# A change to a kernel

A Trainium2 kernel in raw Bass. Each change is traced through the code before it is run; then its result is given, and at the end why.

## The inputs

From the reference program:

~~~python
D_MODEL = 1024
BATCH = 1
SEQ = 512
DEPTH = 2
N_MIXERS = 2
N_SSM_LAYERS = (DEPTH + 1) // 2
N_ATTN_LAYERS = DEPTH // 2
SSM_EXPAND = 2
D_INNER = SSM_EXPAND * D_MODEL
SSM_HEAD_DIM = 64
SSM_HEADS = D_INNER // SSM_HEAD_DIM
SSM_GROUPS = 8
SSM_STATE = 128
SSM_CONV = 4
SSM_CHUNK = 128
SSM_CONV_DIM = D_INNER + 2 * SSM_GROUPS * SSM_STATE
SSM_IN_DIM = 2 * D_INNER + 2 * SSM_GROUPS * SSM_STATE + SSM_HEADS
ATTN_HEAD_DIM = 64
ATTN_HEADS = D_MODEL // (2 * ATTN_HEAD_DIM)
ATTN_V_DIM = 2 * ATTN_HEAD_DIM
Q_BLOCK = 128
D_FF = 2816
FFN_CONV = 3
RMS_EPS = 1e-6
kernel_name = "hybrid_ssd_diffattn_convffn"
_drawn_inputs = setup_inputs
def setup_inputs(seed: int = 0) -> dict:
    key = jax.random.key(seed)
    ks = jax.random.split(key, 24)
    f32 = jnp.float32
    def nrm(k, shape, scale):
        return jax.random.normal(k, shape, f32) * scale
    NS, NA = N_SSM_LAYERS, N_ATTN_LAYERS
    dt0 = jnp.exp(jax.random.uniform(ks[4], (NS, SSM_HEADS), f32, math.log(1e-3), math.log(1e-1)))
    return {
        "x": nrm(ks[0], (BATCH, SEQ, D_MODEL), 1.0),
        "ssm_w_in": nrm(ks[1], (NS, D_MODEL, SSM_IN_DIM), D_MODEL ** -0.5),
        "ssm_conv_w": nrm(ks[2], (NS, SSM_CONV, SSM_CONV_DIM), SSM_CONV ** -0.5),
        "ssm_conv_b": nrm(ks[3], (NS, SSM_CONV_DIM), 0.02),
        "ssm_dt_bias": dt0 + jnp.log(-jnp.expm1(-dt0)),
        "ssm_A_log": jnp.log(jax.random.uniform(ks[5], (NS, SSM_HEADS), f32, 1.0, 16.0)),
        "ssm_D": 1.0 + nrm(ks[6], (NS, SSM_HEADS), 0.1),
        "ssm_norm_g": 1.0 + nrm(ks[7], (NS, D_INNER), 0.1),
        "ssm_w_out": nrm(ks[8], (NS, D_INNER, D_MODEL), D_INNER ** -0.5),
        "attn_w_qkv": nrm(ks[9], (NA, D_MODEL, 3 * D_MODEL), D_MODEL ** -0.5),
        "attn_lambda_q1": nrm(ks[10], (NA, ATTN_HEAD_DIM), 0.1),
        "attn_lambda_k1": nrm(ks[11], (NA, ATTN_HEAD_DIM), 0.1),
        "attn_lambda_q2": nrm(ks[12], (NA, ATTN_HEAD_DIM), 0.1),
        "attn_lambda_k2": nrm(ks[13], (NA, ATTN_HEAD_DIM), 0.1),
        "attn_subln_g": 1.0 + nrm(ks[14], (NA, ATTN_V_DIM), 0.1),
        "attn_w_out": nrm(ks[15], (NA, D_MODEL, D_MODEL), D_MODEL ** -0.5),
        "norm_mix_pre": 1.0 + nrm(ks[16], (DEPTH, D_MODEL), 0.1),
        "norm_mix_post": 1.0 + nrm(ks[17], (DEPTH, D_MODEL), 0.1),
        "norm_ffn_pre": 1.0 + nrm(ks[18], (DEPTH, D_MODEL), 0.1),
        "norm_ffn_post": 1.0 + nrm(ks[19], (DEPTH, D_MODEL), 0.1),
        "ffn_w_up": nrm(ks[20], (DEPTH, D_MODEL, 2 * D_FF), D_MODEL ** -0.5),
        "ffn_conv_w": nrm(ks[21], (DEPTH, FFN_CONV, 2 * D_FF), FFN_CONV ** -0.5),
        "ffn_conv_b": nrm(ks[22], (DEPTH, 2 * D_FF), 0.02),
        "ffn_w_down": nrm(ks[23], (DEPTH, D_FF, D_MODEL), D_FF ** -0.5),
    }
def setup_inputs(seed=0):
    import zlib
    import numpy as np
    out = dict(_drawn_inputs(seed))
    spreads = {}
    factors = {}
    for name, (base, spread) in spreads.items():
        noise = np.random.default_rng([zlib.crc32(name.encode()), seed]).standard_normal(out[name].shape)
        drawn = base * np.exp(spread * noise) if base else spread * noise
        out[name] = __import__('jax').numpy.asarray(drawn.astype(out[name].dtype))
    for name, factor in factors.items():
        out[name] = (out[name] * factor).astype(out[name].dtype)
    return out
~~~

## The kernel

This version passes the check below. Parts that the changes do not touch are left out, as marked.

~~~python
import math
from contextlib import ExitStack, contextmanager
import numpy as np
import concourse.bass as bass
from concourse import mybir
F32 = mybir.dt.float32
F32R = mybir.dt.float32r
ALU = mybir.AluOpType
ACT = mybir.ActivationFunctionType
AX = mybir.AxisListType
P = 128
S = 512
NB = S // P
D = 1024
KC = D // P
# ... lines 16 to 19 left out
SSM_T, FFN_T = 4, 3
# ... lines 21 to 30 left out
SSMW = 4 * (SSM_T + 1) + 4
# ... lines 32 to 39 left out
        self.units, self.chunks, self.width, self.kind, self.prev = units, chunks, width, kind, prev
        self.U0 = prev.U0 + prev.units if prev else 0
        self.Q0 = prev.Q0 + prev.chunks if prev else 0
        self.before = {"in": 0, "out": 0}
# ... lines 44 to 46 left out
def phases():
    made, prev = [], None
    for units, chunks, width, kind in (
            (1 + 6 * NG, 1 + 6 * NG, KC * P, "in"), (2 * KC, KC, KC * P, "out"),
            (2 * FC, 2 * FC, KC * P, "in"), (2 * KC, KC, UW, "out"),
            (3 * NH, 3 * NH, KC * P, "in"), (KC, KC, KC * P, "out"),
            (2 * FC, 2 * FC, KC * P, "in"), (2 * KC, KC, UW, "out")):
# ... lines 54 to 56 left out
class Chain:
    def __init__(self, sem):
        self.sem, self.n, self.dyn = sem, 0, 0
    def __call__(self, ins):
        ins.then_inc(self.sem, 1)
# ... lines 62 to 66 left out
        first = self.n
# ... lines 68 to 72 left out
def trunk(nc, x_in, w_mix, w_sout, w_up0, w_dn0, w_qkv, w_aout, w_up1, w_dn1, params, lam_in, out):
    ctx = ExitStack()
    with ctx:
        MIX, SOUT, UP0, DN0, QKV, AOUT, UP1, DN1 = PH = phases()
        dram_of = dict(zip(PH, (w_mix, w_sout, w_up0, w_dn0, w_qkv, w_aout, w_up1, w_dn1)))
        def sb(name, shape, dt=F32, scope=ctx):
            return scope.enter_context(nc.sbuf_tensor(name, shape, dt))
        def sem(name):
# ... lines 81 to 86 stand in the diff
        lam_v = sb("lam_v", [P, 4 * DH])
        lam_p = sb("lam_p", [P, 2 * DH])
        lam_s = sb("lam_s", [P, 8])
        gsub = sb("gsub", [P, 1])
        slopes = sb("slopes", [P, NH])
        eps = sb("eps", [P, 1])
        ident = sb("ident", [P, P])
        ones = sb("ones", [P, P])
        mean_col = sb("mean_col", [P, 3])
# ... lines 96 to 99 left out
        diag_hi, diag_lo = sb("diag_hi", [P, NB, P], F32R), sb("diag_lo", [P, NB, P], F32R)
        ones_r = sb("ones_r", [P, P], F32R)
        r_pre = sb("r_pre", [P, S])
        ssq = sb("ssq", [P, S])
        sq = sb("sq", [P, 2, S])
        hn_lo = sb("hn_lo", [P, KC, S], F32R)
# ... lines 106 to 111 stand in the diff
            y_lo = sb("y_lo", [P, YC, S], F32R, scope=ssm)
            with ExitStack() as lap:
                acs_bc = sb("acs_bc", [P, HG, S], scope=lap)
                sb("early_hi", [P, HG, S], scope=lap)
                xc = sb("xc", [P, 2, S], scope=lap)
                bT = sb("bT", [P, S], scope=lap)
                cT = sb("cT", [P, S], scope=lap)
                ug_s = sb("ug_s", [P, SSM_T - 1 + S], scope=lap)
                cv_s = sb("cv_s", [P, S], scope=lap)
                btok = sb("btok", [P, NB, P], scope=lap)
                xdd = sb("xdd", [P, NB, HG, HD], scope=lap)
            y_hi = sb("y_hi", [P, YC, S], F32R, scope=ssm)
            sb("gap", [P, 1024], scope=ssm)
            with ExitStack() as lap:
                d_v = sb("d_v", [HS, S], scope=lap)
                d_e = sb("d_e", [HS, S], scope=lap)
                d_z = sb("d_z", [HS, S], scope=lap)
# ... lines 129 to 132 left out
                last_row = sb("last_row", [P, P], scope=lap)
# ... lines 134 to 143 left out
            nacs = sb("nacs", [P, NB, HS], scope=ssm)
            acs_tok = sb("acs_tok", [P, NB, HS], scope=ssm)
            wdec = sb("wdec", [P, NB, HS], scope=ssm)
            acs_g = sb("acs_g", [P, NB, HG], scope=ssm)
            ecs_bc = sb("ecs_bc", [P, HG, S], scope=ssm)
        with ExitStack() as ffn:
# ... lines 150 to 155 stand in the diff
            hb = sb("hb", [P, S], scope=ffn)
            fx_hi, fx_lo = sb("fx_hi", [P, 2, KC * P], F32R, scope=ffn), sb("fx_lo", [P, 2, KC * P], F32R, scope=ffn)
        with ExitStack() as att:
            o_hi = sb("o_hi", [P, NH, S], F32R, scope=att)
            o_lo = sb("o_lo", [P, NH, S], F32R, scope=att)
            qT = sb("qT", [P, 2, S], scope=att)
            kT = sb("kT", [P, 2, S], scope=att)
            vT = sb("vT", [P, 2, S], scope=att)
            vtok = sb("vtok", [P, 2, NB, P], scope=att)
            dist_i = sb("dist_i", [P, S], mybir.dt.int32, scope=att)
            dist = sb("dist", [P, S], scope=att)
            sc = sb("sc", [P, 2, 2, S], scope=att)
            pr = sb("pr", [P, 2, 2, S], scope=att)
            at = sb("at", [P, NB, S], scope=att)
            aT = sb("aT", [P, NB, S], scope=att)
            ob = sb("ob", [P, S], scope=att)
            osq = sb("osq", [P, S], scope=att)
            on = sb("on", [P, S], scope=att)
# ... lines 174 to 179 stand in the diff
        b_x = ctx.enter_context(nc.psum_tensor("b_x", [P, 2, S], F32))
        b_cb = ctx.enter_context(nc.psum_tensor("b_cb", [P, S], F32))
        b_y = ctx.enter_context(nc.psum_tensor("b_y", [P, 2, S], F32))
        scores_in = (b_x, b_y)
# ... lines 184 to 197 stand in the diff
        scaled, x_new, x_new_pool = sem("scaled"), sem("x_new"), sem("x_new_pool")
        hnhi_ready, hnlo_ready = sem("hnhi_ready"), sem("hnlo_ready")
        conv_ready = sem("conv_ready")
        dtv_ready, dtv_back, dt_ready, dt_back = (
            sem("dtv_ready"), sem("dtv_back"), sem("dt_ready"), sem("dt_back"))
        dt_in, dt_exp, al_exp, acs_ready, ecs_ready = (
            sem("dt_in"), sem("dt_exp"), sem("al_exp"), sem("acs_ready"), sem("ecs_ready"))
        dtr_ready, tok_ready, tot_ready, dec_in, dec_exp = (
            sem("dtr_ready"), sem("tok_ready"), sem("tot_ready"), sem("dec_in"), sem("dec_exp"))
        silu_ready = sem("silu_ready")
        trb_ready, trx_ready, cb_ready, st_ready, y_ready = (
            sem("trb_ready"), sem("trx_ready"), sem("cb_ready"), sem("st_ready"), sem("y_ready"))
        btok_ready, skip_ready, col_ready, seg_ready, seg_exp = (
            sem("btok_ready"), sem("skip_ready"), sem("col_ready"), sem("seg_ready"), sem("seg_exp"))
        xw_ready, cbm_ready, prev_ready, m_ready, cs_ready = (
            sem("xw_ready"), sem("cbm_ready"), sem("prev_ready"), sem("m_ready"), sem("cs_ready"))
        y_gated, ysq_ready, ysq_added, y_normed = (
            sem("y_gated"), sem("ysq_ready"), sem("ysq_added"), sem("y_normed"))
        yhi_ready, ylo_ready = sem("yhi_ready"), sem("ylo_ready")
        table_in = sem("table_in")
        gate_ready, hb_ready, hhi_ready, hlo_ready = (
            sem("gate_ready"), sem("hb_ready"), sem("hhi_ready"), sem("hlo_ready"))
        s_ready, s_taken, mx_ready, p_ready, a_ready, tr_ready, tr_copied = (
            sem("s_ready"), sem("s_taken"), sem("mx_ready"), sem("p_ready"),
            sem("a_ready"), sem("tr_ready"), sem("tr_copied"))
        pv_ready, ob_ready, on_ready, ohi_ready, olo_ready = (
            sem("pv_ready"), sem("ob_ready"), sem("on_ready"), sem("ohi_ready"), sem("olo_ready"))
        lam_dots, lam_exps, dist_made = sem("lam_dots"), sem("lam_exps"), sem("dist_made")
        ch = Chain(dve_done)
        N_CONST = 19
        MIX_CHAIN = 4 * (SSM_T - 1) + 10
        ATT_CHAIN = 2 * (4 * 3 + 4)
        order = ["pre0", "group"] + ["post1", "pre1", "post2", "pre2", "head"] + ["post3", "pre3", "post4"]
        norm_no, n = {}, 0
        for name in order:
# ... lines 233 to 238 stand in the diff
        def col(c):
            return par[:, bass.ds(c, 1)]
        WIDE = (UP0, QKV, UP1)
        def slot_of(ph, j):
            return (ph.U0 + j) % 2
        def halves_of(ph, j, first=False):
# ... lines 245 to 250 stand in the diff
            return w_hi[:, slot, 0:ph.width], w_lo[:, slot, 0:ph.width]
        def acc_of(ph, j):
            return bank[(ph.Q0 + j) % 2]
        def first_acc(ph, j):
            return (b_x if j >= 2 else b_y)[:, j % 2, :] if ph in WIDE else acc_of(ph, j)
        def aout_acc(j):
            return b_x[:, j - 2, :] if j in (2, 3) else acc_of(AOUT, j)
        def up_acc(ph, j, first=False):
# ... lines 259 to 265 stand in the diff
            sp.dma_start(raw[:, slot, 0:ph.width], dram_of[ph][j]).then_inc(raw_in[slot], 16)
# ... lines 267 to 284 stand in the diff
            pool.wait_ge(hi_made, ph.U0 + j + 1)
            nc.gpsimd.tensor_tensor(lo, raw[:, slot_of(ph, rep), 0:ph.width], hi.bitcast(F32),
# ... lines 287 to 295 stand in the diff
                k = PH.index(ph) + 1
                if k < len(PH):
                    split(eng, PH[k], j - ph.units, j - ph.units)
            else:
                split(eng, ph, j, j if rep is None else rep)
        def wait_bank(pe, ph, j):
# ... lines 302 to 304 left out
            elif ph is QKV and isinstance(j, int) and j in (4, 5):
                pe.wait_ge(evac["out"], pv.before["out"] + pv.chunks - 5 + j)
            elif isinstance(j, int) and j < 2:
                if pv is not None:
# ... lines 309 to 317 left out
        def product(acc, slot, c, hi, lo, first, last, weights=None):
# ... lines 319 to 323 left out
        def in_unit(pe, ph, j, rep):
            pe.wait_ge(lo_made, ph.U0 + j + 1)
            if ph in (UP0, UP1):
                wait_up_bank(pe, ph, j)
                acc = up_acc(ph, rep)
            else:
                wait_bank(pe, ph, j)
                acc = acc_of(ph, rep)
# ... lines 332 to 335 left out
        def norm_stat(squares, mean):
# ... lines 337 to 339 left out
            last.then_inc(stat_ready, 1)
        def norm_root(act, n):
            act.wait_ge(stat_ready, n + 1)
            nc.scalar.activation(root[:], b_norm[:, 0:NB], ACT.Sqrt, bias=eps[:]).then_inc(root_ready, 1)
        def norm_diag(dve, n, split=False):
            def on_diagonal(dst, r):
                return nc.vector.tensor_tensor(dst[:], ident[:].unsqueeze(1).to_broadcast([P, NB, P]),
                                               r.unsqueeze(2).to_broadcast([P, NB, P]), ALU.mult)
            dve.wait_ge(root_ready, n + 1)
            if not (isinstance(n, int) and n < 1):
                dve.wait_ge(diag_ready, n)
                dve.wait_ge(bc_ready, n)
            if not split:
                nc.vector.reciprocal(rcol[:], root[:]).then_inc(diag_ready, 1)
                return
            ch(nc.vector.reciprocal(rcol[:], root[:]))
            dve.wait_ge(dve_done, ch.value())
            ch(nc.vector.tensor_copy(rcol_hi[:], rcol[:]))
            dve.wait_ge(dve_done, ch.value())
            ch(nc.vector.tensor_tensor(rcol_lo[:], rcol[:], rcol_hi[:].bitcast(F32), ALU.subtract))
            ch(on_diagonal(diag_hi, rcol_hi[:].bitcast(F32)))
            dve.wait_ge(dve_done, ch.value())
            on_diagonal(diag_lo, rcol_lo[:].bitcast(F32)).then_inc(diag_ready, 1)
        def norm_bcast(pe, n, split=False):
# ... lines 364 to 376 left out
        def square(act, n, m, rep, src):
            if isinstance(m, int) and m < 2:
                if n and m == 0:
                    act.wait_ge(sq_added, (KC - 1) * n)
                elif n:
                    act.wait_ge(stat_ready, norm_before(n) + 1)
            else:
                act.wait_ge(sq_added, (KC - 1) * n + m - 1)
            return nc.scalar.activation(sq[:, rep % 2, :], src, ACT.Square)
        def add_square(pool, name, m, rep):
            n = sum_no[name]
            if isinstance(m, int) and m == KC - 1:
                return
            if isinstance(m, int) and m == 0:
                if n:
                    pool.wait_ge(stat_ready, norm_before(n) + 1)
            else:
                pool.wait_ge(sq_added, (KC - 1) * n + m)
            pool.wait_ge(sq_ready, KC * n + m + 1)
            if isinstance(m, int) and m == 0:
                nc.gpsimd.tensor_copy(ssq[:], sq[:, 0, :]).then_inc(sq_added, 1)
            else:
# ... lines 399 to 410 stand in the diff
        GAINS = {0: (None, (0, 0)), 1: ((0, 1), (0, 2)), 2: ((0, 3), (1, 0)), 3: ((1, 1), (1, 2)), 4: ((1, 3), None)}
        POOL_ADDS = {b: () for b in range(1, 4)}
        POOL_ADDS[4] = (1, 3, 5, 6)
        def wait_x(eng, b, m):
            by_pool = m in POOL_ADDS[b]
            n = sum(len(POOL_ADDS[k]) if by_pool else KC - len(POOL_ADDS[k]) for k in range(1, b))
            n += sum((k in POOL_ADDS[b]) == by_pool for k in range(m + 1))
# ... lines 418 to 428 stand in the diff
                wide_start(pe, b, nxt)
                return
            for j in range(2):
                pe.wait_ge(lo_made, nxt.U0 + j + 1)
            for c in range(KC):
                if c == KC - 1:
                    sum_stat(pe, f"pre{b}")
                pe.wait_ge(hnlo_ready, KC * b + c + 1)
                for j in range(2):
                    last = product(acc_of(nxt, j), slot_of(nxt, j), c, hn_hi[:, c, :], hn_lo[:, c, :],
# ... lines 439 to 441 left out
            norm_bcast(pe, norm_no[f"pre{b}"])
        def wide_start(pe, b, nxt):
            def chunk(j, c):
                return product(first_acc(nxt, j), 0, c, hn_hi[:, c, :], hn_lo[:, c, :], c == 0, c == KC - 1,
                               halves_of(nxt, j, True))
            pe.wait_ge(hnhi_ready, KC * b + 1)
            for j in range(4):
                pe.wait_ge(lo_made, nxt.U0 + j + 1)
                wh, wl = halves_of(nxt, j, True)
                nc.tensor.matmul(first_acc(nxt, j), wh[:, 0:P], hn_hi[:, 0, :], start=True, stop=False)
                nc.tensor.matmul(first_acc(nxt, j), wl[:, 0:P], hn_hi[:, 0, :], start=False, stop=False)
            pe.wait_ge(hnlo_ready, KC * b + 1)
            for j in range(4):
                nc.tensor.matmul(first_acc(nxt, j), halves_of(nxt, j, True)[0][:, 0:P], hn_lo[:, 0, :],
                                 start=False, stop=False)
            for c in range(1, KC - 2):
                pe.wait_ge(hnlo_ready, KC * b + c + 1)
                for j in range(4):
                    chunk(j, c)
            for n, j in enumerate((2, 3, 0, 1)):
                for c in (KC - 2, KC - 1):
# ... lines 463 to 478 stand in the diff
                if b:
                    wait_x(act, b, m)
                else:
# ... lines 482 to 488 stand in the diff
            else:
                norm_root(act, norm_no[f"pre{b}"])
                split_hi(act, nxt, 2, 2)
            act.wait_ge(bc_ready, norm_no[f"pre{b}"] + 1)
            nc.scalar.activation(r_pre[:], b_norm[:], ACT.Copy).then_inc(rpre_copied, 1)
        def boundary_pool(pool, b, nxt=None):
            def add(m):
                pool.wait_ge(scaled, sum(len(POOL_ADDS[k]) for k in range(1, b)) + POOL_ADDS[b].index(m) + 1)
                nc.gpsimd.tensor_tensor(x[:, m, :], x[:, m, :], mbuf[:, m, :], ALU.add).then_inc(x_new_pool, 1)
# ... lines 498 to 504 stand in the diff
        def boundary_dve(dve, b, nxt=None):
            def lo(m):
                dve.wait_ge(hnhi_ready, KC * b + m + 1)
                nc.vector.scalar_tensor_tensor(hn_lo[:, m, :], x[:, m, :], gain(*GAINS[b][1], m),
                                               hn_hi[:, m, :].bitcast(F32), ALU.mult, ALU.subtract
# ... lines 510 to 517 stand in the diff
                                                     b_norm[:], ALU.mult, ALU.mult)
                if m in POOL_ADDS[b]:
                    ins.then_inc(scaled, 1)
                else:
                    ch(ins)
                    made[m] = ch.value()
            made = {}
            if b:
                scale(0)
            for m in range(KC):
                if b and 1 < m and m + 1 < KC:
                    scale(m + 1)
                if b and m not in POOL_ADDS[b]:
                    dve.wait_ge(dve_done, made[m])
                    nc.vector.tensor_tensor(x[:, m, :], x[:, m, :], mbuf[:, m, :], ALU.add).then_inc(x_new, 1)
                if b and m == 0:
                    scale(1)
                if m and GAINS[b][1] is not None:
                    lo(m - 1)
                if b and m == 1:
                    scale(2)
            if GAINS[b][1] is not None:
                lo(KC - 1)
                if b:
                    split_lo_dve(dve, nxt, 4)
                norm_diag(dve, norm_no[f"pre{b}"])
                if not b:
                    split_lo_dve(dve, nxt, 2)
                dve.wait_ge(rpre_copied, b + 1)
        def out_halves_pe(pe, ph, i, hi, lo, tiles, ready=None, mid=None):
            for q in range(4):
                half, s = divmod(q, 2)
                pe.wait_ge(lo_made, ph.U0 + 4 * i + q + 1)
# ... lines 551 to 563 left out
        def sout_start(pe):
            def part(u, ks):
                m = u % 4
                for k in ks:
                    pe.wait_ge(ylo_ready, Y_ORDER.index(k) + 1)
# ... lines 569 to 571 left out
            def begin(u):
                pe.wait_ge(lo_made, SOUT.U0 + u + 1)
# ... lines 574 to 595 left out
            norm_bcast(pe, norm_no["group"] + NG - 1, split=True)
# ... lines 597 to 601 left out
                part(u, range(KC, YC)).then_inc(unit_done, 1)
        def out_chunk_act(act, ph, m, rep, b, units_before):
            act.wait_ge(unit_done, ph.U0 + units_before)
            if ph is SOUT and isinstance(m, int) and m < 4:
                acc = sout_acc(m)
            elif ph is AOUT and isinstance(m, int) and m < 4:
# ... lines 608 to 614 stand in the diff
                ahead(split, eng, ph, 4 * i + 2, 2)
            ahead(split, eng, ph, 4 * i + 3, 3)
# ... lines 617 to 625 stand in the diff
                chunk(2 * i + 1, 1, 4 * i + 4)
        def out_wholes(eng, ph, i, split, chunk, last=False):
# ... lines 628 to 636 stand in the diff
                chunk(2 * i + 1, 1, 2 * i + 2)
        def out_phase(eng, ph, body, split, chunk):
            n = KC // 2
            if ph is SOUT:
                for m in range(4):
                    ahead(split, eng, SOUT, 6 + m, m % 2)
                    chunk(m, m % 2, 5 + m)
                body(eng, ph, 2, split, chunk)
            elif ph is AOUT:
                ahead(split, eng, AOUT, 4, 4)
                chunk(0, 0, 1)
                ahead(split, eng, AOUT, 5, 5)
                for m in range(1, 4):
                    chunk(m, m % 2, m + 1)
                body(eng, ph, 2, split, chunk)
            else:
                body(eng, ph, 0, split, chunk)
                with eng.Fori(1, n - 1) as i:
                    body(eng, ph, i, split, chunk)
            body(eng, ph, n - 1, split, chunk, True)
        def out_phase_act(act, ph, body, b, nxt=None):
            nc.scalar.activation(spare[:], eps[:], ACT.Sqrt).then_inc(table_in, 1)
            act.wait_ge(table_in, b)
            out_phase(act, ph, body, split_hi, lambda m, rep, u: out_chunk_act(act, ph, m, rep, b, u))
            boundary_act(act, b, nxt)
        def out_phase_pool(pool, ph, body, b, nxt=None):
            def no_split(eng, ph, j, rep):
                return
            out_phase(pool, ph, body, no_split, lambda m, rep, u: add_square(pool, f"post{b}", m, rep))
            boundary_pool(pool, b, nxt)
        def out_phase_dve(dve, ph, b, nxt=None, first=2):
            dve.wait_ge(lo_made, ph.U0 + first)
            if first % 2:
                split_lo_dve(dve, ph, first)
            with dve.Fori((first + 1) // 2, ph.units // 2) as i:
# ... lines 672 to 678 stand in the diff
            dve.wait_ge(unit_done, ph.U0 + j + (3 if first and j < 2 else 1))
            if not (isinstance(n_conv, int) and n_conv == 0):
                dve.wait_ge(conv_ready, n_conv)
            acc = up_acc(ph, rep, first) if ph in (UP0, UP1) else acc_of(ph, rep)[:]
            nc.vector.tensor_tensor(ug[:, taps - 1:taps - 1 + S], acc[:], r_pre[:],
                                    ALU.mult).then_inc(evac["in"], 1)
            dve.wait_ge(evac["in"], ph.before["in"] + j + 1)
            ch(nc.vector.tensor_scalar(dst, ug[:, taps - 1:taps - 1 + S], col(wcol + taps - 1), col(wcol + taps),
                                       ALU.mult, ALU.add))
            if mid is not None:
                mid()
            for t in range(taps - 1):
                dve.wait_ge(dve_done, ch.value())
                ins = nc.vector.scalar_tensor_tensor(dst, ug[:, t:t + S], col(wcol + t), dst, ALU.mult, ALU.add)
# ... lines 693 to 717 left out
        def turn_pe(pe, g, first=False):
# ... lines 719 to 739 left out
        def mix_pe(pe, g, first=False):
# ... lines 741 to 777 left out
        def segments(act, g, first=False):
# ... lines 779 to 787 left out
        def squares_act(act, g):
            for jj in range(2):
                act.wait_ge(y_gated, 2 * g - 1 + jj)
                nc.scalar.activation(yt[:, jj, :], y_at(2 * g - 2 + jj), ACT.Square).then_inc(ysq_ready, 1)
        def take_btok(act, g, first=False):
# ... lines 793 to 796 left out
        def mix_act(act, g, first=False, last=False):
# ... lines 798 to 837 left out
            for jj in range(2):
                nc.scalar.activation(yt[:, jj, :], xc[:, jj, :], ACT.Copy,
                                     scale=col(SSM0 + SSMW * g + 4 * (SSM_T + 1) + jj)).then_inc(skip_ready, 1)
# ... lines 841 to 849 left out
            nc.scalar.activation(m_t[:], m_t[:], ACT.Exp, scale=-1.0).then_inc(seg_exp, 1)
# ... lines 851 to 855 left out
        def add_y_squares(pool, g):
            pool.wait_ge(ysq_ready, 2 * g)
            nc.gpsimd.tensor_tensor(yt[:, 0, :], yt[:, 0, :], yt[:, 1, :], ALU.add).then_inc(ysq_added, 1)
        def mix_pool(pool, g, first=False):
# ... lines 860 to 874 left out
        def y_gate_dve(dve, g):
# ... lines 876 to 880 left out
            for jj in range(2):
                dve.wait_ge(dve_done, ch.value() - 1 + jj)
                nc.vector.tensor_tensor(y_at(2 * g - 2 + jj), yt[:, jj, :], zs[:, jj, :], ALU.mult).then_inc(y_gated, 1)
        def y_norm_dve(dve, g):
            dve.wait_ge(bc_ready, norm_no["group"] + g)
# ... lines 886 to 892 left out
        def dt_dve(dve):
            def step(ins):
                ch(ins)
                dve.wait_ge(dve_done, ch.value())
# ... lines 897 to 909 left out
            nc.vector.scalar_tensor_tensor(dt_tok[:].rearrange("p c h -> p (c h)"), t_p[:], 2.0, t_v[:],
                                           ALU.mult, ALU.add).then_inc(dt_ready, 1)
        def acs_dve(dve):
# ... lines 913 to 915 left out
            dve.wait_ge(dve_done, ch.value())
# ... lines 917 to 920 left out
        def prev_dve(dve, g):
# ... lines 922 to 926 left out
            for c in range(1, NB - 1):
                dve.wait_ge(dve_done, ch.value())
# ... lines 929 to 931 left out
                dve.wait_ge(dve_done, ch.value())
# ... lines 933 to 941 left out
        def mix_dve(dve, g, first=False, last=False):
# ... lines 943 to 957 left out
            if first:
# ... lines 959 to 961 left out
                nc.vector.tensor_copy(acs_tok[:].rearrange("p c h -> p (c h)"),
                                      b_cb[:, 0:NB * HS]).then_inc(tok_ready, 1)
                dve.wait_ge(tok_ready, 1)
                nc.vector.tensor_copy(acs_g[:], acs_tok[:, :, 0:HG]).then_inc(col_ready, 1)
                dve.wait_ge(dve_done, ch.value())
# ... lines 967 to 972 left out
            nc.vector.tensor_tensor(zs[:, 0, :], acc_of(MIX, 5)[:], r_pre[:], ALU.mult).then_inc(evac["in"], 1)
            if first:
                dve.wait_ge(tot_ready, 1)
                nc.vector.tensor_tensor(wdec[:].rearrange("p c h -> p (c h)"), b_cb[:, 0:NB * HS],
                                        nacs[:].rearrange("p c h -> p (c h)"), ALU.add).then_inc(dec_in, 1)
            ahead(split_lo_dve, dve, MIX, 7 + 6 * g, 7)
            if first:
                dve.wait_ge(dec_exp, 1)
                ch(nc.vector.tensor_tensor(wdec[:], wdec[:], dt_tok[:], ALU.mult))
                dve.wait_ge(dve_done, ch.value())
# ... lines 983 to 985 left out
            nc.vector.tensor_tensor(zs[:, 1, :], acc_of(MIX, 6)[:], r_pre[:], ALU.mult).then_inc(evac["in"], 1)
# ... lines 987 to 1013 left out
        def y_split_dve(dve, ks):
            for k in ks:
                dve.wait_ge(yhi_ready, Y_ORDER.index(k) + 1)
# ... lines 1017 to 1052 left out
        def ffn_pool(pool, dn):
            pool.wait_ge(lo_made, dn.U0 + 2)
        def ffn_dve(dve, up, layer):
# ... lines 1056 to 1060 left out
            def pair(m, rep, gate=None, up_half=None, first=False):
                def lo(j, r):
                    return None if j is None else lambda: ahead(split_lo_dve, dve, up, j, j if isinstance(j, int) else r)
# ... lines 1064 to 1082 left out
            dve.wait_ge(dve_done, ch.value())
# ... lines 1084 to 1095 left out
        def aout_step(pe, j, c):
            if c == 0:
                pe.wait_ge(lo_made, AOUT.U0 + j + 1)
# ... lines 1099 to 1107 left out
        def att_pe(pe, h, b):
# ... lines 1109 to 1146 left out
            if one:
                pe.wait_ge(evac["in"], QKV.before["in"] + 3 * h + (1 if starting else 0))
# ... lines 1149 to 1186 left out
        def att_act(act, h, b):
# ... lines 1188 to 1230 left out
            if two:
                act.wait_ge(pv_ready, h - 1)
                nc.scalar.activation(ob[:], b_pv[:], ACT.Copy)
                nc.scalar.activation(osq[:], b_pv[:], ACT.Square).then_inc(ob_ready, 1)
# ... lines 1235 to 1246 left out
        def att_dve(dve, h, b):
# ... lines 1248 to 1251 left out
            def take(j, dst):
                u = 3 * h + j
                first = isinstance(u, int) and u < 4
                dve.wait_ge(unit_done, QKV.U0 + u + (3 if first and u < 2 else 1))
                acc = first_acc(QKV, u) if first else acc_of(QKV, rep + j)
# ... lines 1257 to 1262 left out
            def biased(i):
# ... lines 1264 to 1267 left out
                nc.vector.scalar_tensor_tensor(
                    sc[:, sl, :, 0:keys], dist[:, S - keys:S].unsqueeze(1).to_broadcast([P, 2, keys]),
                    slopes[:, bass.ds(h - 1, 1)], scores_in[sl][:, :, 0:keys], ALU.mult, ALU.add).then_inc(s_taken, 1)
# ... lines 1271 to 1273 left out
            def combine(i):
# ... lines 1275 to 1281 left out
                dve.wait_ge(dve_done, ch.value())
                ch(nc.vector.tensor_scalar(cf[:, sl, 1:2], cf[:, sl, 1:2], lam_s[:, 4:5], None, ALU.mult))
                ch(nc.vector.tensor_scalar(at[:, i, 0:keys], pr[:, sl, 0, 0:keys], cf[:, sl, 0:1], None, ALU.mult))
                dve.wait_ge(dve_done, ch.value())
                nc.vector.scalar_tensor_tensor(at[:, i, 0:keys], pr[:, sl, 1, 0:keys], cf[:, sl, 1:2],
                                               at[:, i, 0:keys], ALU.mult, ALU.add).then_inc(a_ready, 1)
            if proj:
                take(0, qT)
            if isinstance(h, int) and h == 1:
# ... lines 1291 to 1293 left out
                dve.wait_ge(dve_done, ch.value())
                ch(nc.vector.tensor_scalar(lam_s[:, 4:5], lam_s[:, 4:5], -LAMBDA_INIT, None, ALU.add))
                dve.wait_ge(dve_done, ch.value())
# ... lines 1297 to 1312 left out
            if two:
                dve.wait_ge(bc_ready, norm_no["head"] + h - 1)
# ... lines 1315 to 1323 left out
        def att_rounds(eng, part, chained=None, plain=2):
# ... lines 1325 to 1338 left out
        def _(sp):
            load_unit(sp, MIX, 0, 0)
            sp.dma_start(par[:], params).then_inc(par_in, 16)
            load_unit(sp, MIX, 1, 1)
            for m in range(KC):
                sp.dma_start(x[:, m, :], x_in[:, m, :]).then_inc(x_in_s[m], 16)
            sp.dma_start(lam_v[:], lam_in.partition_broadcast(P)).then_inc(lam_in_s, 16)
            def group(g, first=False):
                for c in range(6):
                    if c == 4 and first:
                        load_unit(sp, MIX, 1 + c, 1 + c)
                        sp.wait_ge(acs_ready, 1)
                        sp.dma_start(scratch[0], d_acs[:]).then_inc(acs_out, 16)
                        sp.wait_ge(ecs_ready, 1)
                        sp.dma_start(scratch[1], d_z[:]).then_inc(ecs_out, 16)
                    if c == 5 and first:
                        load_unit(sp, MIX, 1 + c, 1 + c)
                        sp.wait_ge(acs_out, 16)
                        sp.dma_start(acs_bc[:], scratch[0, 0:HG, :].partition_broadcast(P)).then_inc(acs_in, 16)
                        sp.wait_ge(ecs_out, 16)
                        sp.dma_start(ecs_bc[:], scratch[1, 0:HG, :].partition_broadcast(P)).then_inc(ecs_in, 16)
                    if c == 5 and not first:
                        sp.wait_ge(prev_ready, g)
                        sp.wait_ge(cs_ready, g)
                        rows = scratch[1, bass.ds(HG * g, HG), :]
                        sp.dma_start(ecs_bc[:], rows.partition_broadcast(P)).then_inc(ecs_in, 16)
                    if not (first and c in (0, 4, 5)):
                        load_unit(sp, MIX, 1 + 6 * g + c, 1 + c)
                    if c == 1 and not first:
                        sp.wait_ge(seg_ready, g)
                        rows = scratch[0, bass.ds(HG * g, HG), :]
                        sp.dma_start(acs_bc[:], rows.partition_broadcast(P)).then_inc(acs_in, 16)
            group(0, True)
# ... lines 1372 to 1378 stand in the diff
                wait_x(sp, 4, m)
                sp.dma_start(out[:, m, :], x[:, m, :]).then_inc(y_sent, 16)
            sp.wait_ge(y_sent, 16 * KC)
        @block.gpsimd
        def _(pool):
# ... lines 1384 to 1388 left out
            def picked(tile, base, step, cmp, fill, width=P):
                pool.wait_ge(consts, n)
                const(nc.gpsimd.affine_select(out=tile, in_=tile, compare_op=cmp, fill=fill, base=base,
                                              pattern=[[step, width]], channel_multiplier=1))
# ... lines 1393 to 1434 left out
        def _(act):
# ... lines 1436 to 1467 left out
        def _(dve):
# ... lines 1469 to 1478 left out
            nc.vector.tensor_scalar(d_v[:], d_v[:], par[0:HS, DTB:DTB + 1], None, ALU.add).then_inc(dtv_ready, 1)
# ... lines 1480 to 1499 left out
            dve.wait_ge(dve_done, ch.value())
            nc.vector.tensor_reduce(lam_s[:, 0:2], lam_p[:].rearrange("p (a d) -> p a d", a=2), AX.X,
                                    ALU.add).then_inc(lam_dots, 1)
# ... lines 1503 to 1509 left out
        def _(pe):
# ... lines 1511 to 1524 left out
            for j in (4, 5):
                pe.wait_ge(lo_made, AOUT.U0 + j + 1)
# ... lines 1527 to 1531 left out
            with pe.Fori(3, KC // 2) as i:
                for s in range(2):
                    pe.wait_ge(lo_made, AOUT.U0 + 2 * i + s + 1)
# ... lines 1535 to 1542 left out
def _tiles(w, cols, k0=0, k1=None):
# ... lines 1544 to 1619 left out
~~~

## The check

Each version is built for the chip and then run in the instruction-level simulator with its race detector on. The run must end, and the outputs must be finite and agree with the reference within bounds. A version can fail by a data race, a semaphore race, a deadlock, NaN or inf, wrong values, a read of memory that it has not written, or a refusal by the build. The simulator fills memory that was never written with NaN and refuses most reads of bytes that still belong to an earlier tile.

## Change 1, to the kernel above

~~~diff
--- before.py
+++ after.py
@@ -81,6 +81,7 @@
             return ctx.enter_context(nc.semaphore(name))
         x = sb("x", [P, KC, S])
         raw = sb("raw", [P, 2, UW])
+        raw3 = sb("raw3", [P, KC * P])
         w_hi = sb("w_hi", [P, 2, UW], F32R)
         w_lo = sb("w_lo", [P, 2, UW], F32R)
         par = sb("par", [P, NPAR])
@@ -106,6 +107,8 @@
         with ExitStack() as lap:
             mbuf = sb("mbuf", [P, KC, S], scope=lap)
         hn_hi = sb("hn_hi", [P, KC, S], F32R)
+        with ExitStack() as lap:
+            sq_all = sb("sq_all", [P, KC, S], scope=lap)
         with ExitStack() as ssm:
             with ExitStack() as lap:
                 ybuf = sb("ybuf", [P, YC, S], scope=lap)
@@ -150,6 +153,8 @@
             h_hi = sb("h_hi", [P, FC, S], F32R, scope=ffn)
             h_lo = sb("h_lo", [P, FC, S], F32R, scope=ffn)
             ug_f = sb("ug_f", [P, FFN_T - 1 + S], scope=ffn)
+            with ExitStack() as lap:
+                fw_hi, fw_lo = sb("fw_hi", [P, KC * P], F32R, scope=lap), sb("fw_lo", [P, KC * P], F32R, scope=lap)
             cg = sb("cg", [P, S], scope=ffn)
             cu = sb("cu", [P, S], scope=ffn)
             sg = sb("sg", [P, S], scope=ffn)
@@ -174,6 +179,7 @@
             nmx = sb("nmx", [P, 2, 2], scope=att)
             den = sb("den", [P, 2, 2], scope=att)
             cf = sb("cf", [P, 2, 2], scope=att)
+            aw_hi, aw_lo = sb("aw_hi", [P, KC * P], F32R, scope=att), sb("aw_lo", [P, KC * P], F32R, scope=att)
             ax_hi, ax_lo = sb("ax_hi", [P, 2, KC * P], F32R, scope=att), sb("ax_lo", [P, 2, KC * P], F32R, scope=att)
         bank = [ctx.enter_context(nc.psum_tensor(f"bank{i}", [P, S], F32)) for i in range(2)]
         b_norm = ctx.enter_context(nc.psum_tensor("b_norm", [P, S], F32))
@@ -184,14 +190,14 @@
         b_tr, b_pv = b_cb, b_norm
         scratch = nc.dram_tensor("scratch", [2, HS, S], F32).ap()
         par_in, lam_in_s, x_in_s = sem("par_in"), sem("lam_in_s"), [sem(f"x_in{m}") for m in range(KC)]
-        raw_in = [sem("raw_in0"), sem("raw_in1")]
+        raw_in, raw3_in = [sem("raw_in0"), sem("raw_in1")], sem("raw3_in")
         acs_out, ecs_out, acs_in, ecs_in = sem("acs_out"), sem("ecs_out"), sem("acs_in"), sem("ecs_in")
         y_sent = sem("y_sent")
         hi_made, lo_made, unit_done = sem("hi_made"), sem("lo_made"), sem("unit_done")
         evac = {"in": sem("evac_in"), "out": sem("evac_out")}
         dve_done = sem("dve_done")
         consts = sem("consts")
-        sq_ready, sq_added = sem("sq_ready"), sem("sq_added")
+        sq_ready, sq_added, sq_half = sem("sq_ready"), sem("sq_added"), sem("sq_half")
         stat_ready, root_ready, diag_ready, bc_ready = (
             sem("stat_ready"), sem("root_ready"), sem("diag_ready"), sem("bc_ready"))
         rpre_copied = sem("rpre_copied")
@@ -233,6 +239,8 @@
             norm_no[name] = n
             n += {"group": NG, "head": NH}.get(name, 1)
         sum_no = {name: n for n, name in enumerate(x for x in order if x not in ("group", "head"))}
+        sums_whole = [f"pre{b}" for b in range(1, 4)]
+        norms_post = [f"post{b}" for b in range(1, 5)]
         def gain(layer, kind, m):
             c = NORM0 + (layer * 4 + kind) * KC + m
             return par[:, c:c + 1]
@@ -245,6 +253,8 @@
             if first and ph in WIDE and j < 2:
                 hi, lo = (ax_hi, ax_lo) if ph is QKV else (fx_hi, fx_lo)
                 return hi[:, j, 0:ph.width], lo[:, j, 0:ph.width]
+            if first and ph in WIDE and j == 3:
+                return (aw_hi[:], aw_lo[:]) if ph is QKV else (fw_hi[:], fw_lo[:])
             if first and ph is AOUT and j in (2, 3):
                 return ax_hi[:, j - 2, 0:ph.width], ax_lo[:, j - 2, 0:ph.width]
             slot = slot_of(ph, j)
@@ -259,7 +269,20 @@
             if first:
                 return first_acc(ph, j)
             return b_x[:, j % 2, :] if j % 4 >= 2 else acc_of(ph, j)
+        def raw_of(ph, j, first=False):
+            return raw3[:] if first and ph in WIDE and j == 3 else raw[:, slot_of(ph, j), 0:ph.width]
+        def raw_landed(eng, ph, j, rep, first=False):
+            slot = slot_of(ph, rep)
+            if first and ph in WIDE and j == 3:
+                eng.wait_ge(raw3_in, 16 * (WIDE.index(ph) + 1))
+                return
+            apart = [w for w in WIDE if slot_of(w, 3) == slot and w.U0 <= ph.U0 and not (w is ph and first and j < 3)]
+            eng.wait_ge(raw_in[slot], 8 * (ph.U0 + j) + (16 - 8 * slot) - 16 * len(apart))
         def load_unit(sp, ph, j, rep):
+            if ph in WIDE and isinstance(j, int) and j == 3:
+                sp.wait_ge(lo_made, ph.U0)
+                sp.dma_start(raw3[:], dram_of[ph][j]).then_inc(raw3_in, 16)
+                return
             slot = slot_of(ph, rep)
             if not (isinstance(j, int) and ph.U0 + j < 2):
                 sp.wait_ge(lo_made, ph.U0 + j - 1)
@@ -267,18 +290,18 @@
         def split_hi(act, ph, j, rep):
             slot, U = slot_of(ph, rep), ph.U0 + j
             first = (ph in WIDE or ph is AOUT) and isinstance(j, int)
-            act.wait_ge(raw_in[slot], 8 * U + (16 - 8 * slot))
+            raw_landed(act, ph, j, rep, isinstance(j, int))
             if ph is AOUT and first and j in (2, 3):
                 act.wait_ge(unit_done, QKV.U0 + 4)
             elif ph is AOUT and first and j in (4, 5):
                 act.wait_ge(unit_done, U - 3)
-            elif first and ph in WIDE and j < 2:
+            elif first and ph in WIDE and j in (0, 1, 3):
                 act.wait_ge(unit_done, ph.U0 - 2)
-            elif ph in WIDE and first and j in (2, 3, 4, 5):
+            elif ph in WIDE and first and j in (2, 4, 5):
                 act.wait_ge(unit_done, U - 3)
             elif not (isinstance(j, int) and U < 2):
                 act.wait_ge(unit_done, U - 1)
-            nc.scalar.activation(halves_of(ph, rep, first and j < 4)[0], raw[:, slot, 0:ph.width],
+            nc.scalar.activation(halves_of(ph, rep, first and j < 4)[0], raw_of(ph, rep, first and j < 4),
                                  ACT.Copy).then_inc(hi_made, 1)
         def split_lo(pool, ph, j, rep):
             hi, lo = halves_of(ph, rep, ph is AOUT and isinstance(j, int))
@@ -287,9 +310,10 @@
                                     ALU.subtract).then_inc(lo_made, 1)
         def split_lo_dve(dve, ph, j, rep=None):
             rep = j if rep is None else rep
-            hi, lo = halves_of(ph, rep, isinstance(j, int) and j < 2)
+            first = ph in WIDE and isinstance(j, int) and j < 4
+            hi, lo = halves_of(ph, rep, first)
             dve.wait_ge(hi_made, ph.U0 + j + 1)
-            nc.vector.tensor_tensor(lo, raw[:, slot_of(ph, rep), 0:ph.width], hi.bitcast(F32),
+            nc.vector.tensor_tensor(lo, raw_of(ph, rep, first), hi.bitcast(F32),
                                     ALU.subtract).then_inc(lo_made, 1)
         def ahead(split, eng, ph, j, rep=None):
             if isinstance(j, int) and j >= ph.units:
@@ -399,12 +423,20 @@
                 nc.gpsimd.tensor_tensor(ssq[:], ssq[:], sq[:, rep % 2, :], ALU.add).then_inc(sq_added, 1)
         def sum_stat(pe, name):
             n = sum_no[name]
+            post = name in norms_post
             pe.wait_ge(sq_added, (KC - 1) * (n + 1))
+            whole = name in sums_whole
             for b in range(NB):
-                nc.tensor.matmul(b_norm[:, b:b + 1], ssq[:, b * P:(b + 1) * P], mean_col[:, 0:1],
-                                 start=b == 0, stop=False)
-            pe.wait_ge(sq_ready, KC * (n + 1))
+                last = nc.tensor.matmul(b_norm[:, b:b + 1], ssq[:, b * P:(b + 1) * P], mean_col[:, 0:1],
+                                        start=b == 0, stop=whole and b == NB - 1)
+            if whole:
+                last.then_inc(stat_ready, 1)
+                return
             for b in range(NB):
+                if post and b == 0:
+                    pe.wait_ge(sq_half, norms_post.index(name) + 1)
+                if b == (NB // 2 if post else 0):
+                    pe.wait_ge(sq_ready, KC * (n + 1))
                 last = nc.tensor.matmul(b_norm[:, b:b + 1], sq[:, (KC - 1) % 2, b * P:(b + 1) * P],
                                         mean_col[:, 0:1], start=False, stop=b == NB - 1)
             last.then_inc(stat_ready, 1)
@@ -418,11 +450,18 @@
             eng.wait_ge(x_new_pool if by_pool else x_new, n)
         def wait_x_scaled(eng, b):
             wait_x(eng, b, KC - 1)
+        def unread(pe, n):
+            for _ in range(n):
+                nc.tensor.matmul(b_cb[:], ones_r[:], diag_hi[:].rearrange("p b t -> p (b t)"), start=True, stop=True)
         def boundary_pe(pe, b, nxt=None):
             if b:
                 pe.wait_ge(rpre_copied, b)
                 sum_stat(pe, f"post{b}")
+                if nxt is not None:
+                    unread(pe, 3)
                 norm_bcast(pe, norm_no[f"post{b}"])
+                if nxt is not None:
+                    unread(pe, 6)
             if nxt is None:
                 return
             if nxt in WIDE:
@@ -463,16 +502,13 @@
                     pe.wait_ge(hnlo_ready, KC * b + c + 1)
                     last = chunk(j, c)
                 last.then_inc(unit_done, 1)
-                if n == 0:
-                    wait_x_scaled(pe, b)
+                if n == 1:
                     sum_stat(pe, f"pre{b}")
                 elif n == 2:
                     norm_bcast(pe, norm_no[f"pre{b}"])
         def boundary_act(act, b, nxt=None):
             if b:
                 norm_root(act, norm_no[f"post{b}"])
-                if nxt is not None:
-                    split_hi(act, nxt, 3, 3)
             if GAINS[b][1] is None:
                 return
             for m in range(KC):
@@ -482,7 +518,10 @@
                     act.wait_ge(x_in_s[m], 16)
                 nc.scalar.activation(hn_hi[:, m, :], x[:, m, :], ACT.Copy,
                                      scale=gain(*GAINS[b][1], m)).then_inc(hnhi_ready, 1)
-                square(act, sum_no[f"pre{b}"], m, m, x[:, m, :]).then_inc(sq_ready, 1)
+                if b:
+                    nc.scalar.activation(sq_all[:, m, :], x[:, m, :], ACT.Square).then_inc(sq_ready, 1)
+                else:
+                    square(act, sum_no[f"pre{b}"], m, m, x[:, m, :]).then_inc(sq_ready, 1)
             if b:
                 split_hi(act, nxt, 4, 4)
                 norm_root(act, norm_no[f"pre{b}"])
@@ -498,7 +537,7 @@
             for m in range(KC):
                 if b and m in POOL_ADDS[b]:
                     add(m)
-                if nxt is not None and m:
+                if nxt is MIX and m:
                     add_square(pool, f"pre{b}", m - 1, m - 1)
             if nxt is not None:
                 pool.wait_ge(lo_made, nxt.U0 + (5 if nxt in WIDE else 3))
@@ -510,8 +549,6 @@
                                                ).then_inc(hnlo_ready, 1)
             if b:
                 norm_diag(dve, norm_no[f"post{b}"])
-                if nxt is not None:
-                    split_lo_dve(dve, nxt, 3)
                 dve.wait_ge(bc_ready, norm_no[f"post{b}"] + 1)
             def scale(m):
                 ins = nc.vector.scalar_tensor_tensor(mbuf[:, m, :], mbuf[:, m, :], gain(*GAINS[b][0], m),
@@ -521,7 +558,39 @@
                 else:
                     ch(ins)
                     made[m] = ch.value()
+            def add(m):
+                dve.wait_ge(dve_done, made[m])
+                nc.vector.tensor_tensor(x[:, m, :], x[:, m, :], mbuf[:, m, :], ALU.add).then_inc(x_new, 1)
+            def sum_square(m):
+                n = sum_no[f"pre{b}"]
+                dve.wait_ge(sq_ready, KC * n + m + 1)
+                if m > 1:
+                    dve.wait_ge(sq_added, (KC - 1) * n + m - 1)
+                nc.vector.tensor_tensor(ssq[:], sq_all[:, 0, :] if m == 1 else ssq[:], sq_all[:, m, :],
+                                        ALU.add).then_inc(sq_added, 1)
             made = {}
+            if nxt in WIDE:
+                for m in range(2):
+                    scale(m)
+                    add(m)
+                for m in range(2):
+                    lo(m)
+                scale(2)
+                add(2)
+                for m in range(2, KC):
+                    if m + 1 < KC:
+                        scale(m + 1)
+                    lo(m)
+                    if m + 1 < KC:
+                        add(m + 1)
+                    if m in (4, 5, 6):
+                        sum_square(m - 3)
+                for m in range(4, KC):
+                    sum_square(m)
+                split_lo_dve(dve, nxt, 4)
+                norm_diag(dve, norm_no[f"pre{b}"])
+                dve.wait_ge(rpre_copied, b + 1)
+                return
             if b:
                 scale(0)
             for m in range(KC):
@@ -608,7 +677,13 @@
                 acc = aout_acc(m)
             else:
                 acc = acc_of(ph, rep)
-            square(act, sum_no[f"post{b}"], m, rep, acc[:]).then_inc(sq_ready, 1)
+            if isinstance(m, int) and m == KC - 1:
+                act.wait_ge(sq_added, (KC - 1) * sum_no[f"post{b}"] + m - 1)
+                for half, done in ((0, sq_half), (1, sq_ready)):
+                    cols = slice(half * S // 2, (half + 1) * S // 2)
+                    nc.scalar.activation(sq[:, rep % 2, cols], acc[:, cols], ACT.Square).then_inc(done, 1)
+            else:
+                square(act, sum_no[f"post{b}"], m, rep, acc[:]).then_inc(sq_ready, 1)
             nc.scalar.activation(mbuf[:, m, :], acc[:], ACT.Copy).then_inc(evac["out"], 1)
         def out_halves(eng, ph, i, split, chunk, last=False):
             if not (ph in (DN0, DN1) and isinstance(i, int) and i == 0):
@@ -617,9 +692,10 @@
             ahead(split, eng, ph, 4 * i + 4, 4)
             if last:
                 ahead(split, eng, ph, 4 * i + 5, 5)
-                ahead(split, eng, ph, 4 * i + 6, 6)
             chunk(2 * i, 0, 4 * i + 3)
             if last:
+                ahead(split, eng, ph, 4 * i + 6, 6)
+                ahead(split, eng, ph, 4 * i + 7, 7)
                 chunk(2 * i + 1, 1, 4 * i + 4)
             else:
                 ahead(split, eng, ph, 4 * i + 5, 5)
@@ -628,9 +704,10 @@
             ahead(split, eng, ph, 2 * i + 2, 2)
             if last:
                 ahead(split, eng, ph, 2 * i + 3, 3)
-                ahead(split, eng, ph, 2 * i + 4, 4)
             chunk(2 * i, 0, 2 * i + 1)
             if last:
+                ahead(split, eng, ph, 2 * i + 4, 4)
+                ahead(split, eng, ph, 2 * i + 5, 5)
                 chunk(2 * i + 1, 1, 2 * i + 2)
             else:
                 ahead(split, eng, ph, 2 * i + 3, 3)
@@ -672,7 +749,7 @@
                 split_lo_dve(dve, ph, 2 * i, 0)
                 split_lo_dve(dve, ph, 2 * i + 1, 1)
             if nxt is not None:
-                for j in range(3):
+                for j in range(4):
                     split_lo_dve(dve, nxt, j)
             boundary_dve(dve, b, nxt)
         def conv(dve, ph, j, rep, ug, taps, wcol, dst, n_conv, mid=None, first=False):
@@ -1372,7 +1449,9 @@
             with sp.Fori(1, NG) as g:
                 group(g)
             for ph in PH[1:]:
-                with sp.Fori(0, ph.units // 2) as i:
+                for j in range(4 if ph in WIDE else 0):
+                    load_unit(sp, ph, j, j)
+                with sp.Fori(2 if ph in WIDE else 0, ph.units // 2) as i:
                     load_unit(sp, ph, 2 * i, 0)
                     load_unit(sp, ph, 2 * i + 1, 1)
             for m in range(KC):
~~~

### Trace

1. Hunks in order:
   - New `raw3` [P, KC*P], 4096 B.
   - `sq_all`, 16 KiB, in a closed lap at the base shared by `ssm`, `ffn` and `att`.
   - `fw_hi/fw_lo` in a lap under `cg, cu, sg, hb`; `aw_hi/aw_lo` in `att`.
   - Semaphores `raw3_in`, `sq_half`; lists `sums_whole`, `norms_post`.
   - `halves_of`, `raw_of`, `raw_landed`, `load_unit`, `split_hi`, `split_lo_dve` send unit 3 of a wide phase through `raw3` and fw/aw.
   - `sum_stat` takes all of pre1..3 from `ssq`, and post sums by halves.
   - `unread` matmuls into `b_cb`.
   - `wide_start` loses `wait_x_scaled`, and its statistic moves to n == 1.
   - ACT squares into `sq_all`; Pool drops pre sums; DVE takes them in a new order.
   - The last chunk's square is halved; unit 2 and 3 splits move; SP loads 0..3 outside the loop.

2. Phase numbers: NG=8, FC=22, NH=8 give U0 = 0, 49, 65, 109, 125, 149, 157, 201. All wide phases start odd, so unit 3 has slot 0.

3. Do the `raw_in` thresholds still count? UP0 unit 1 is U=66, slot 0: 8*66+16 = 544 = 34 loads (0..66 even), and `not (w is ph and first and j < 3)` keeps unit 3 uncounted. UP0 unit 5, U=70: 576-16 = 560 = 35 loads, with 68 absent. UP0 unit 4 is slot 1: 8*69+8 = 560 = 35 odd loads. DN0's U=110 subtracts one load, AOUT's slot 0 two, UP1 from unit 5 three. Symbolic j has `first` false and counts its own phase, correct beyond unit 3. `raw3_in` waits 16, 32, 48. The counts agree.

4. Can a load overwrite unread raw? Unit 3 waits `lo_made >= U0`; `raw3`'s previous reader is far earlier. Unit 4 waits U0+3, so unit 2 of slot 1 was read. Unit 5 waits U0+4, so unit 1 was read. Only one load per raw semaphore is in flight. `Fori(2, ...)` begins at unit 4, so none is loaded twice.

5. Does the split order hang? The last SOUT trip, i=3, sends 16, 17 (next 0, 1), chunk 6, then 18, 19 (next 2, 3), chunk 7. AOUT's i=3 gives 8, 9, chunk 6, 10, 11, chunk 7. DVE now runs `range(4)` before the boundary and unit 4 inside it, so `lo_made` stays in unit order. Load 2 needs lo of 0; load 3 follows; hi 3 needs only `raw3_in` and `unit_done >= U0-2`. None waits for chunk 7. DN1 has no next phase, and `ahead` returns nothing there.

6. Who lives under fw and aw? In `ffn`, h_hi and h_lo are 45056 B each and `ug_f` 2056 B, so fw is at about 92168..100360, exactly under four 2048 B tiles, before `fx_hi`. Writing fw in SOUT's end waits for 14 units of SOUT; y_lo and y_hi lie below 65536. In AOUT's end the residents there are aw, small attention tiles and the start of ax, whose units 2 and 3 are done. `aw` begins near 92208, over DN0-time `cg..hb` and the first bytes of `fx_hi`, whose last uses precede h and DN0's completed units. DN0's still-read h tiles end at 90112.

7. Can `cg` be written while PE reads `fw_hi`? PE finishes units in order 2, 3, 0, 1. Conv of j=0 waits `U0 + 0 + 3`, conv of j=1 U0+4, and j=2 U0+3. Each implies unit 3 done; `sg` and `hb` come after conv output. PE reads fw through `halves_of(nxt, j, True)`, the same name that `split_hi` and `split_lo_dve` write.

8. Does `sq_all` collide? It occupies 0..16384 of the scopes: y_lo, h_hi, or o_hi. ACT writes it after `wait_x`, itself after the post broadcast, which PE issues after the whole output phase. The Trainium skill (TensorE) says matmuls complete in program order. The next phase writes h_hi or o_hi only after r_pre, which depends on `sum_square(7)`. `hn_hi[m]` shares memory with `mbuf[m]`, and `x_new` follows the add that reads it.

9. Is `sq_added` sound with two incrementing engines? A pre sum makes m=1..7, seven increments. m=1 waits `sq_ready >= 8n+2`; m=2 waits 7n+1; m=7 waits 7n+6. Pool's seven post increments precede, since DVE has passed that post root. Pool's next m=0 waits the pre statistic, after DVE's seven. The same chain protects `ssq`. Pool's pre additions are gone for b=1..3 and kept for MIX.

10. Does removing `wait_x_scaled` expose `b_norm`? DVE `scale` reads it. PE's pre statistic waits 7(n+1), whose last increment needs the square of x[7], hence add(7), hence `dve_done` covering every scale. All readers are finished. Chunks 0..7 need hnlo, and DVE produces all of these before the last sums; no cycle through unit 4, whose hi needs `unit_done >= U0+1`.

11. Halved square: `sq_ready` still gets 8 per sum and `sq_half` one. ACT waits 7n+6, so m=5's use of sq[1] is over. PE reads columns 0..255 after `sq_half`, the rest after `sq_ready`. For `pre0` the wait sits at b=0. The single group of `pre1..3` sums all eight squares and stops at b=3.

12. `unread`: operands are F32R SBUF, output 512 fp32, one bank. `diag_hi` was written in the group norms (at boundary 3, last in the head norms) and ordered to PE by `diag_ready`; its next writer waits for later `bc_ready`. `b_cb` readers in MIX or attention feed products PE has already consumed. `sout_acc` is left out; were it to use `b_cb`, ACT's copies precede the `sq_ready` PE has waited for. Nothing reads the results.

13. Space: `att` rises to about `ffn`'s 116744 B (92208 + 8192 + 16384 = 116784), so growth is about 4.1 KiB with `raw3`. Shared tiles printed: x 16384, raw and w 33792, hn 32768, sq, ssq and r_pre 8192, diag and ones_r 8704, and roughly 5 KiB more. That comes to about 216 to 217 KiB against the 224 KiB active in the Trainium skill's SBUF page. The previous version was near 212.5 KiB by the same sum, already beyond the 208 KiB figure. Correction to the listing: diag pair and ones_r are 4096+512 B, not 8704. Left-out mask lines prevent an exact total.

14. Weighing: counts, overlays and handoffs close. The riskiest new access is DVE and PE sharing `b_norm` without `wait_x_scaled`; it is closed by `pe.wait_ge(sq_added, (KC - 1) * (n + 1))`. The residual doubt is the unseen space total and `b_cb`'s left-out readers. The forecast is a pass.

Verdict before the run: it passes the check (chance of passing: 80 in 100).

### Result

The version passed the check. It also gave the right result on a Trainium2 chip.

## Why change 1 passed

A near version deadlocked:

~~~text
DeadlockException: Deadlock detected!
simulate(): machine quiescent with 42 timeline(s) still parked — deadlock:
  core 0 I-1121: parked on SemWait { wait: SyncWait { sync_type: semaphore, id: 128, ant_name: Some("stat_ready"), wait_mode: sem_ge_imm, wait_value: Some(11), wait_reg: None }, receive_overhead_ns: 8 }
  core 0 I-2803: parked on SemWait { wait: SyncWait { sync_type: semaphore, id: 129, ant_name: Some("root_ready"), wait_mode: sem_ge_imm, wait_value: Some(11), wait_reg: None }, receive_overhead_ns: 11 }
[cut]
~~~

From that version to this one:

~~~diff
--- before.py
+++ after.py
@@ -559,5 +559,37 @@
                     ch(ins)
                     made[m] = ch.value()
+            def add(m):
+                dve.wait_ge(dve_done, made[m])
+                nc.vector.tensor_tensor(x[:, m, :], x[:, m, :], mbuf[:, m, :], ALU.add).then_inc(x_new, 1)
+            def sum_square(m):
+                n = sum_no[f"pre{b}"]
+                dve.wait_ge(sq_ready, KC * n + m + 1)
+                if m > 1:
+                    dve.wait_ge(sq_added, (KC - 1) * n + m - 1)
+                nc.vector.tensor_tensor(ssq[:], sq_all[:, 0, :] if m == 1 else ssq[:], sq_all[:, m, :],
+                                        ALU.add).then_inc(sq_added, 1)
             made = {}
+            if nxt in WIDE:
+                for m in range(2):
+                    scale(m)
+                    add(m)
+                for m in range(2):
+                    lo(m)
+                scale(2)
+                add(2)
+                for m in range(2, KC):
+                    if m + 1 < KC:
+                        scale(m + 1)
+                    lo(m)
+                    if m + 1 < KC:
+                        add(m + 1)
+                    if m in (4, 5, 6):
+                        sum_square(m - 3)
+                for m in range(4, KC):
+                    sum_square(m)
+                split_lo_dve(dve, nxt, 4)
+                norm_diag(dve, norm_no[f"pre{b}"])
+                dve.wait_ge(rpre_copied, b + 1)
+                return
             if b:
                 scale(0)
~~~

It could most easily have broken at the count `sq_added`. The change takes Pool's additions away for the pre norms of boundaries 1 to 3 (`if nxt is MIX and m:`), yet `sum_stat` still waits `pe.wait_ge(sq_added, (KC - 1) * (n + 1))`. DVE's `sum_square(m)`, m = 1 to 7, supplies the missing seven increments, and its own `sq_added` waits keep the running sum in `ssq` ordered.

The near version lacks `sum_square` and the whole `if nxt in WIDE:` block. With order pre0 = 0, group = 1 to 8 and post1 = 9, pre1 is norm 10, and its sum number is 2. PE needs `sq_added` at 21; only pre0 and post1 have counted, 14. PE therefore never makes pre1's statistic. `norm_root` waits `stat_ready` at 11 and `norm_diag` waits `root_ready` at 11, exactly the two printed values; I-1121 is likely ACT and I-2803 likely DVE. PE's own parked wait is not in the printed part of the message.

The rule comes from the code: whoever takes over a sum must make all its increments. The same block lets the removed `wait_x_scaled` be harmless: the seventh increment needs the square of x[7], hence every scale that reads `b_norm`.

The trace in hindsight. Step 9 decided it: seven DVE increments per pre sum, with the thresholds right; step 10 adds the `b_norm` order. Step 6 is false in "aw, small attention tiles and the start of ax": `ax_hi` starts at about 92208 + 8192 = 100400, and `fw` ends at about 100360, so only small tiles and `aw` lie there; the overlay still holds. Step 13's first "8704" was corrected there to 4608. Its total, about 216.5 KiB, rests on an unprinted `UW` and a guessed 5 KiB; the pass settles that the build fits. Step 12 rests on left-out readers of `b_cb` and on `sout_acc`; the pass and the chip run showed no harm.

To carry over. When a change moves a running sum from one engine to another, count the increments that each sum still receives against the consumer's unchanged wait, with real norm and sum numbers. Then check that the last increment also implies whatever a removed wait used to guarantee.
